# A change to a kernel

A Trainium2 kernel in Tile. Each change is traced through the code before it is run; then its result is given, and at the end why.

## The inputs

From the reference program:

~~~python
D_MODEL = 2048
BATCH = 1
SEQ = 256
DEPTH = 2
N_MIXERS = 2
BLOCK = 128
NEG_INF = -1e30
RMS_EPS = 1e-6
FOX_HEAD_DIM = 64
FOX_HEADS = D_MODEL // FOX_HEAD_DIM
FOX_WIDTH = FOX_HEADS * FOX_HEAD_DIM
FOX_IN = 4 * FOX_WIDTH + FOX_HEADS
SWA_HEAD_DIM = 64
SWA_Q_HEADS = D_MODEL // SWA_HEAD_DIM
SWA_KV_HEADS = SWA_Q_HEADS // 8
SWA_GROUP = SWA_Q_HEADS // SWA_KV_HEADS
SWA_WINDOW = 128
SWA_WIDTH = SWA_Q_HEADS * SWA_HEAD_DIM
SWA_KV_WIDTH = SWA_KV_HEADS * SWA_HEAD_DIM
SWA_IN = 2 * SWA_WIDTH + 2 * SWA_KV_WIDTH
ROPE_THETA = 500000.0
ROT_DIM = SWA_HEAD_DIM // 4
N_FOX_LAYERS = (DEPTH + 1) // 2
N_SWA_LAYERS = DEPTH // 2
kernel_name = "fox_swa_sink_interleaved_gated_hybrid"
_drawn_inputs = setup_inputs
def setup_inputs(seed: int = 0) -> dict:
    key = jax.random.key(seed)
    ks = jax.random.split(key, 10)
    x = jax.random.normal(ks[0], (BATCH, SEQ, D_MODEL), jnp.float32)
    norm_g = 1.0 + 0.02 * jax.random.normal(ks[1], (DEPTH, D_MODEL), jnp.float32)
    fox_w_in = jax.random.normal(ks[2], (N_FOX_LAYERS, D_MODEL, FOX_IN), jnp.float32) * D_MODEL ** -0.5
    fox_b_f = (jnp.linspace(1.0, 6.0, FOX_HEADS, dtype=jnp.float32)[None, :]
               + 0.1 * jax.random.normal(ks[3], (N_FOX_LAYERS, FOX_HEADS), jnp.float32))
    fox_w_out = jax.random.normal(ks[4], (N_FOX_LAYERS, FOX_WIDTH, D_MODEL), jnp.float32) * FOX_WIDTH ** -0.5
    swa_w_in = jax.random.normal(ks[5], (N_SWA_LAYERS, D_MODEL, SWA_IN), jnp.float32) * D_MODEL ** -0.5
    swa_sinks = 0.5 * jax.random.normal(ks[6], (N_SWA_LAYERS, SWA_Q_HEADS), jnp.float32)
    swa_w_out = jax.random.normal(ks[7], (N_SWA_LAYERS, SWA_WIDTH, D_MODEL), jnp.float32) * SWA_WIDTH ** -0.5
    final_g = 1.0 + 0.02 * jax.random.normal(ks[8], (D_MODEL,), jnp.float32)
    return {"x": x, "norm_g": norm_g, "fox_w_in": fox_w_in, "fox_b_f": fox_b_f,
            "fox_w_out": fox_w_out, "swa_w_in": swa_w_in, "swa_sinks": swa_sinks,
            "swa_w_out": swa_w_out, "final_g": final_g}
def setup_inputs(seed=0):
    import zlib
    import numpy as np
    out = dict(_drawn_inputs(seed))
    spreads = {}
    factors = {'norm_g': 6.62, 'swa_sinks': 60.662, 'final_g': 8.166}
    for name, (base, spread) in spreads.items():
        noise = np.random.default_rng([zlib.crc32(name.encode()), seed]).standard_normal(out[name].shape)
        drawn = base * np.exp(spread * noise) if base else spread * noise
        out[name] = __import__('jax').numpy.asarray(drawn.astype(out[name].dtype))
    for name, factor in factors.items():
        out[name] = (out[name] * factor).astype(out[name].dtype)
    return out
~~~

## The kernel

This version passes the check below. Parts that the changes do not touch are left out, as marked.

~~~python
from contextlib import ExitStack
import numpy as np
import concourse.bass as bass
import concourse.tile as tile
from concourse import mybir
from concourse.masks import make_identity
from concourse._compat import with_exitstack
F32 = mybir.dt.float32
F32R = mybir.dt.float32r
AF = mybir.ActivationFunctionType
ALU = mybir.AluOpType
AX = mybir.AxisListType
P = 128
S = 256
D = 2048
KT = D // P
H = 32
HD = 64
KVH = 4
ROT = 16
EPS = 1e-6
HP = 200
WARM = 7
V_PARTS = (1, (1, 1), 1, 2, 2, 3, 3, 2)
QK_PARTS = (1, (1, 1), 1, 2, 2, 4, 4)
NORM0 = 74
FORGET = 8
FORGOT = 22
SINK = 8
BIAS = 14
SCALE_DUE = 8
FOX_DUE = ((21, 51), (51, 82), 111)
FOX_ODD = ((21, 51), (51, 82), 118)
FOX_FIRST = ((58, 94, 14, 32), (75, 109), 125)
FOX_NEXT = ((26, 54), (56, 86), 116)
SWA_DUE = ((35, 64), (52, 80), 90)
SECOND = 10
HALVES = 2
QBUFS = 1
KBUFS = 1
WBUFS = 5
LOOK = WBUFS - 2
NEG = -1e30
LOWEST = -3.4e38
SCALE = HD ** -0.5
@with_exitstack
def trunk(
    ctx: ExitStack,
    tc: tile.TileContext,
    xt_d: bass.AP,
# ... lines 51 to 62 left out
):
    nc = tc.nc
    def mm(*args, **kw):
        tc.keep_in_program_order(nc.tensor.matmul(*args, **kw))
    def transpose(out, in_, ident):
        tc.keep_in_program_order(nc.tensor.transpose(out, in_, ident))
    cpool = ctx.enter_context(tc.tile_pool(name="const", bufs=1))
    g_sb = cpool.tile([P, 3, KT], F32, name="g_sb")
    nc.scalar.dma_start(out=g_sb, in_=g_d)
    big = ctx.enter_context(tc.tile_pool(name="big", bufs=1))
    wpool = ctx.enter_context(tc.tile_pool(name="weights", bufs=WBUFS))
    work = ctx.enter_context(tc.tile_pool(name="work", bufs=2))
    dram = ctx.enter_context(tc.tile_pool(name="dram", bufs=1, space=bass.MemoryType.DRAM))
    ps_acc = ctx.enter_context(tc.tile_pool(name="ps_acc", bufs=2, space=bass.MemoryType.PSUM))
    ps_s = ctx.enter_context(tc.tile_pool(name="ps_s", bufs=1, space=bass.MemoryType.PSUM))
    ps_t = ctx.enter_context(tc.tile_pool(name="ps_t", bufs=2, space=bass.MemoryType.PSUM))
    xs = big.tile([P, KT, 2, S], F32R, name="xs")
    ys = big.tile([P, KT, 2, S], F32R, name="ys")
    xT = big.tile([P, KT, S], F32, name="xT")
    clock = [0]
    due = {}
    def after(steps, fn):
        due.setdefault(clock[0] + max(steps, 1), []).append(fn)
    def tick():
        clock[0] += 1
        for fn in due.pop(clock[0], ()):
            with tc.high_priority(HP):
                fn()
    ones = cpool.tile([P, P], F32, name="ones")
    nc.vector.memset(ones, 1.0)
    warm = ps_s.tile([P, 2, 512], F32, tag="S", name="warm")[:, 0, :]
    for _ in range(WARM):
        mm(warm[:, 0:P], ones, ones, start=True, stop=True)
    def fill_where_not(ap, pattern, base, mult):
        return nc.gpsimd.affine_select(
            out=ap, in_=ap, compare_op=ALU.is_ge, fill=NEG, base=base,
            pattern=pattern, channel_multiplier=mult,
        )
    def inv_rms(sums, name, ps):
        for i, a in enumerate(sums):
            mm(ps[:, 0:S], ones, a, start=i == 0, stop=i == len(sums) - 1)
        v = cpool.tile([P, S], F32, tag="rms_v", name=f"v_{name}")
        nc.vector.tensor_scalar(v, ps[:, 0:S], 1.0 / D, EPS, op0=ALU.mult, op1=ALU.add)
        both = cpool.tile([P, S + 2], F32, tag="rms_r", name=f"r_{name}", bufs=2)
        r = both[:, 0:S]
        nc.scalar.activation(r, v, AF.Ln)
        nc.scalar.activation(r, r, AF.Exp, scale=-0.5)
        t = cpool.tile([P, S], F32, tag="rms_t", name=f"t_{name}")
        nc.vector.scalar_tensor_tensor(out=t, in0=r, scalar=-0.5, in1=r, op0=ALU.mult, op1=ALU.mult)
        nc.vector.tensor_mul(t, t, v)
        nc.vector.scalar_tensor_tensor(out=r, in0=t, scalar=1.5, in1=r, op0=ALU.add, op1=ALU.mult)
        for th in range(2):
            nc.vector.tensor_tensor_reduce(
                out=t[:, 0:P], in0=r[:, th * P : (th + 1) * P], in1=ident, scale=1.0, scalar=0.0,
                op0=ALU.mult, op1=ALU.add, accum_out=both[:, S + th : S + th + 1],
            )
        return both
    def split_x(kt, layer):
        g = g_sb[:, layer, kt : kt + 1]
        nc.scalar.activation(xs[:, kt, 0, :], xT[:, kt, :], AF.Copy, scale=g)
        nc.vector.scalar_tensor_tensor(
            out=xs[:, kt, 1, :], in0=xT[:, kt, :], scalar=g, in1=xs[:, kt, 0, :].bitcast(F32),
            op0=ALU.mult, op1=ALU.subtract,
        )
    class Unit:
        def __init__(self, pieces, kind, consume, n=256, acts=None, halves=True, stages=(), acc=None, apart=None):
            self.kind, self.consume, self.n, self.halves = kind, consume, n, halves
            self.stages, self.acc = stages, acc or (ps_acc, "acc")
            self.apart = apart
            self.acts = xs if acts is None else acts
            self.parts, kt = [], 0
            for src, sizes in pieces:
                off = 0
                for s in sizes:
                    self.parts.append((src, off, sum(sizes), kt, s))
                    off += s
                    kt += s
            assert kt == KT
            self.ps = [None, None]
    loaded = {}
    state = {}
    asked = set()
    def ask(unit, p, eng):
        src, off, total, _, _ = unit.parts[p]
        n = unit.n
        if off == 0 and (unit, p) not in asked:
            asked.add((unit, p))
            given = unit.stages[p] if p < len(unit.stages) else None
            if given is None:
                raw = wpool.tile([P, 1024], F32, tag="wraw", name="wraw", bufs=4)
            else:
                pool, tag, size, bufs = given
                raw = pool.tile([P, size], F32, tag=tag, name="wraw", bufs=bufs)
# ... lines 156 to 165 left out
    def load(unit, p):
        src, off, _, _, s = unit.parts[p]
# ... lines 168 to 170 left out
        w = wpool.tile([P, 2048], F32R, tag="w", name="w")
# ... lines 172 to 178 left out
    def block(unit, p, c):
        _, _, _, kt0, s = unit.parts[p]
        w, a = loaded[unit, p], unit.acts
        if p == 0 and (c == 0 or unit.apart):
            pool, tag, banks = unit.apart if c == 1 else (*unit.acc, 2)
            ps = pool.tile([P, banks, 512], F32, tag=tag, name="acc")
# ... lines 185 to 189 left out
        both, ps = unit.ps[c], unit.ps[c][:, 0:n]
        cs = slice(c * P, (c + 1) * P)
        def operands(i):
            kt = kt0 + i
            if unit.kind == "tok":
                return a[:, kt, 0, cs], a[:, kt, 1, cs], w[:, i]
            return w[:, i, 0, cs], w[:, i, 1, cs], a[:, kt]
        first, last = kt0 == 0, kt0 + s == KT
        ops = [operands(i) for i in range(s)]
        def done():
            if p < len(unit.parts) - 1:
                return
            if unit.apart:
                unit.consume(c, both)
            elif c == 1 and unit.kind == "tok":
                for i in range(2):
                    unit.consume(i, unit.ps[i])
            elif c == 1:
                unit.consume(unit.both)
        def narrow():
            for i, (_, sl, mv) in enumerate(ops):
                mm(ps, sl, mv[:, 0, :], start=False, stop=last and i == s - 1)
                if i % 2:
                    tick()
            done()
        if unit.halves:
            for i, (sh, _, mv) in enumerate(ops):
                mm(both, sh, mv.rearrange("p h n -> p (h n)"), start=first and i == 0, stop=False)
                if i % 2:
                    tick()
# ... lines 220 to 222 left out
        if n == 512:
            for i, (sh, sl, mv) in enumerate(ops):
                mm(ps, sh, mv[:, 0, :], start=first and i == 0, stop=False)
                mm(ps, sh, mv[:, 1, :], start=False, stop=False)
                tick()
                mm(ps, sl, mv[:, 0, :], start=False, stop=last and i == s - 1)
                tick()
        else:
            for i, (sh, sl, mv) in enumerate(ops):
                mm(ps, sh, mv[:, 0, :], start=first and i == 0, stop=False)
                mm(ps, sl, mv[:, 0, :], start=False, stop=False)
            for i, (sh, _, mv) in enumerate(ops):
                mm(ps, sh, mv[:, 1, :], start=False, stop=last and i == s - 1)
                tick()
        done()
        return lambda: None
    def low_half(ps):
        s = work.tile([P, 2, S], F32, tag="half", name="half", bufs=HALVES)
        nc.scalar.copy(s, ps[:, :, S : 2 * S])
        return s
    def each(row):
        return row.unsqueeze(1).to_broadcast([P, 2, S])
    def quarters(src):
        return [(src[q // 2][:, q % 2 * 4 : q % 2 * 4 + 4, :], [4]) for q in range(4)]
    def whole(src, kind, consume, **kw):
        return Unit(quarters(src), kind, consume, **kw)
    def silu(z):
        e = work.tile([P, 2, S], F32, tag="gate_e", name="gate_e", bufs=1)[:, 0 : z.shape[1], :]
        nc.scalar.activation(e, z, AF.Abs)
        nc.scalar.activation(e, e, AF.Exp, scale=-1.0)
        nc.scalar.activation(e, e, AF.Ln, bias=1.0)
        nc.vector.scalar_tensor_tensor(
            out=e, in0=z, scalar=0.0, in1=e, op0=ALU.min, op1=ALU.subtract
        )
        nc.scalar.activation(e, e, AF.Exp)
        nc.vector.tensor_mul(z, z, e)
    def gate_consumer(get_r, group):
        def consume(ps):
            g = group.gt = work.tile([P, 2, S], F32, tag="gt", name="gt", bufs=3)
            nc.vector.tensor_add(g, ps[:, :, 0:S], low_half(ps))
            nc.vector.tensor_mul(g, g, each(get_r()[:, 0:S]))
            silu(g)
        return consume
    BLK = ((slice(0, P), 0), (slice(P, 3 * P), 1))
    def exps(st, nm):
        l = work.tile([P, 2, 2], F32, tag="l", name="l")
        for hh in range(2):
            for rng, qb in BLK:
                nc.scalar.activation(
                    st[:, hh, rng], st[:, hh, rng], AF.Exp,
                    bias=nm[:, qb, hh : hh + 1], accum_out=l[:, qb, hh : hh + 1],
                )
        return l
    def normalise(st, l):
        rl = work.tile([P, 2, 2], F32, tag="rl", name="rl")
        nc.vector.reciprocal(rl, l)
        for hh in range(2):
            for rng, qb in BLK:
                nc.vector.tensor_scalar_mul(st[:, hh, rng], st[:, hh, rng], rl[:, qb, hh : hh + 1])
    def fold(st, l):
        rl = work.tile([P, 2, 2], F32, tag="rl", name="rl")
        nc.vector.reciprocal(rl, l)
        first, second, third = (st[:, :, i * P : (i + 1) * P] for i in range(3))
        for hh in range(2):
            nc.scalar.mul(first[:, hh], first[:, hh], rl[:, 0, hh : hh + 1])
        nc.vector.tensor_add(second, second, third)
        for hh in range(2):
            nc.scalar.mul(second[:, hh], second[:, hh], rl[:, 1, hh : hh + 1])
    TOP, BOTTOM = slice(0, HD), slice(HD, P)
    def stack_q(t):
        q2 = work.tile([P, 2, 2, S], F32R, tag="q2", name="q2", bufs=QBUFS)
        for hh, (w, other) in enumerate(((TOP, BOTTOM), (BOTTOM, TOP))):
            nc.scalar.copy(q2[w, :, hh, :], t[w])
            nc.vector.tensor_sub(q2[other, :, hh, :], t[w], q2[w, :, hh, :].bitcast(F32))
        return [q2[:, j] for j in range(2)]
    class Pair:
        def __init__(self, j, operands, scale, soft, prepare):
            self.j, self.operands, self.scale, self.soft = j, operands, scale, soft
            self.prepare = prepare
        def early(self):
            self.bias = self.prepare()
        def product(self, out, hh, qb, keys):
            q2, kk = self.operands()
            mm(out, q2[:, hh, qb * P : (qb + 1) * P], kk[hh][:, :, 0:keys], start=True, stop=True)
        def reduce(self, high, hh, rng, qb):
            st = self.st[:, hh, rng]
            nc.vector.tensor_tensor_reduce(
                out=st, in0=high, in1=st, scale=self.scale, scalar=LOWEST,
                op0=ALU.add, op1=ALU.max, accum_out=self.mx[:, qb, hh : hh + 1],
            )
        def s(self):
            self.st = work.tile([P, 2, 3 * P], F32, tag="st", name="st")
            self.mx = work.tile([P, 2, 2], F32, tag="mx", name="mx")
            rng, qb = BLK[1]
            ps = ps_s.tile([P, 2, 512], F32, tag="S", name="ps_s")
            for hh in range(2):
                self.product(ps[:, hh], hh, qb, S)
            nc.vector.tensor_add(self.st[:, :, rng], ps[:, :, S:], self.bias[:, :, rng])
            for hh in range(2):
                self.reduce(ps[:, hh, 0:S], hh, rng, qb)
            after(self.second, self.s_first)
        def s_first(self):
            rng, qb = BLK[0]
            ps = ps_s.tile([P, 2, 512], F32, tag="S", name="ps_s")[:, 0, :]
            ps = ps.rearrange("p (h a k) -> p h a k", h=2, k=P)
            for hh in range(2):
                self.product(ps[:, hh], hh, qb, P)
            nc.vector.tensor_add(self.st[:, :, rng], ps[:, :, 1, :], self.bias[:, :, rng])
            for hh in range(2):
                self.reduce(ps[:, hh, 0, :], hh, rng, qb)
            self.soft(self.st, self.mx)
        def t(self, hh, group):
            pt = ps_t.tile([P, 512], F32, tag="T", name="pt")
            for b in range(3):
                transpose(pt[:, b * P : (b + 1) * P], self.st[:, hh, b * P : (b + 1) * P], ident)
            nc.scalar.copy(group.new_pts(self.j, hh)[:, hh, self.j, :], pt[:, 0 : 3 * P])
        def later(self, group, s, t, second=SECOND, bias=BIAS):
            self.second = second
            after(s - bias, self.early)
            after(s, self.s)
            after(t, lambda: self.t(0, group))
            after(t + 4, lambda: self.t(1, group))
    class JointPair(Pair):
        def s(self):
            self.st = work.tile([P, 2, 3 * P], F32, tag="st", name="st")
            self.mx = work.tile([P, 2, 2], F32, tag="mx", name="mx")
            ps = ps_s.tile([P, 2, 512], F32, tag="S", name="ps_s2")
            first = ps[:, :, S:].rearrange("p h (a k) -> p h a k", k=P)
            q2, kk = self.operands()
            for hh in range(2):
                self.product(first[:, hh], hh, 0, P)
            for hh in range(2):
                for part in range(2):
                    mm(
                        ps[:, hh, 0:S], q2[:, hh, P : 2 * P], kk[hh][:, part, :],
                        start=part == 0, stop=part == 1,
                    )
            (rng0, _), (rng1, _) = BLK
            nc.vector.tensor_add(self.st[:, :, rng0], first[:, :, 1, :], self.bias[:, :, rng0])
            for hh in range(2):
                self.reduce(first[:, hh, 0, :], hh, rng0, 0)
            for hh in range(2):
                nc.vector.tensor_tensor_reduce(
                    out=self.st[:, hh, rng1], in0=ps[:, hh, 0:S], in1=self.bias[:, hh, rng1],
                    scale=self.scale, scalar=LOWEST, op0=ALU.add, op1=ALU.max,
                    accum_out=self.mx[:, 1, hh : hh + 1],
                )
            self.soft(self.st, self.mx)
        def later(self, group, s, t):
            after(s, self.s)
            after(t, lambda: self.both_t(group))
        def both_t(self, group):
            pt = ps_t.tile([P, 512], F32, tag="T", name="pt_w")
            pt = pt.rearrange("p (h b k) -> p h b k", h=2, b=2)
            for hh in range(2):
                for b in range(2):
                    transpose(pt[:, hh, b, :], self.st[:, hh, b * P : (b + 1) * P], ident)
            pts = group.new_pts(self.j, 0)[:, :, self.j, :]
            nc.scalar.copy(pts[:, :, 0:P], pt[:, :, 0, :])
            nc.vector.tensor_mul(
                pts[:, :, P:].rearrange("p h (b k) -> p h b k", b=2),
                pt[:, :, 1, :].unsqueeze(2).to_broadcast([P, 2, 2, P]),
                apart.unsqueeze(1).to_broadcast([P, 2, 2, P]),
            )
    class Group:
        pts_home = work, "pts"
        def new_pts(self, j, hh):
            if j == hh == 0:
                pool, tag = self.pts_home
                self.pts = pool.tile([P, 2, 2, 3 * P], F32, tag=tag, name="pts", bufs=1)
            return self.pts
        def attend(self, kt, due, together, same):
            self.kt = kt
            for j, steps in enumerate(due[0:2]):
                self.pair(j).later(self, *steps)
            if together:
                after(due[2], lambda: self.values(together, same))
        def values(self, together, same):
            psys = []
            for G in together:
                psy = ps_t.tile([P, 512], F32, tag="T", name="psy")
                psys.append(psy)
                for js in [slice(0, 2)] if same else [slice(j, j + 1) for j in range(2)]:
                    for hh in range(2):
                        o = psy[hh * HD : (hh + 1) * HD, :].rearrange("p (j n) -> p j n", j=2)[:, js, :]
                        p = G.pts[:, hh, js, :]
                        v = [G.v_of(js.start, b, hh) for b in range(2)]
                        mm(o, v[0], p[:, :, 0:S], start=True, stop=False)
                        mm(o[:, :, P:S], v[1], p[:, :, S : 3 * P], start=False, stop=True)
            for G, psy in zip(together, psys):
                y = G.gt
                out = ys[:, G.kt : G.kt + 2]
                nc.vector.tensor_mul(y, psy.rearrange("p (j n) -> p j n", j=2), y)
                nc.scalar.copy(out[:, :, 0, :], y)
                nc.vector.tensor_sub(out[:, :, 1, :], y, out[:, :, 0, :].bitcast(F32))
    fox_scope = tc.tile_pool(name="fox", bufs=2)
    fox = fox_scope.__enter__()
    r0 = lambda: state["r0"]
    negc_d = dram.tile([H, 3 * P], F32, name="negc_d")
    cq = fox.tile([P, 2, H], F32, name="cq", bufs=1)
    once = fox.tile([P, 2, 3 * P], F32, tag="bc", name="once").rearrange("p a b -> p (a b)")
    ones_row, z, a = (once[0:H, i * S : (i + 1) * S] for i in range(3))
    nc.gpsimd.memset(ones_row, 1.0)
    def forget(zt):
        pt = ps_t.tile([P, 512], F32, tag="T", name="pt_z")
        for th in range(2):
            transpose(pt[0:H, th * P : (th + 1) * P], zt[:, th, :], ident)
        nc.vector.tensor_scalar_add(z, pt[0:H, 0:S], bf_sb)
        nc.scalar.activation(a, z, AF.Abs)
        nc.scalar.activation(a, a, AF.Exp, scale=-1.0)
        nc.scalar.activation(a, a, AF.Ln, bias=1.0)
        nc.vector.scalar_tensor_tensor(out=z, in0=z, scalar=0.0, in1=a, op0=ALU.min, op1=ALU.subtract)
        c = fox.tile([H, S], F32, name="c", bufs=1)
        nc.vector.tensor_tensor_scan(c, ones_row, z, 0.0, op0=ALU.mult, op1=ALU.add)
        nc.vector.tensor_scalar_mul(a, c, -1.0)
        nc.gpsimd.dma_start(out=negc_d[:, 0:P], in_=a[:, 0:P])
        nc.gpsimd.dma_start(out=negc_d[:, P : 3 * P], in_=a)
        def back():
            pt = ps_t.tile([P, 512], F32, tag="T", name="pt_c")
            for th in range(2):
                transpose(pt[:, th * H : (th + 1) * H], c[:, th * P : (th + 1) * P], ident[0:H, 0:H])
            state["forgot"] = True
            nc.vector.tensor_copy(cq, pt[:, 0 : 2 * H].rearrange("p (t h) -> p t h", t=2))
        after(FORGOT, back)
    def scaled(out, ps, scale):
        nc.scalar.activation(out, ps[:, 0:256], AF.Copy, scale=scale)
        nc.vector.scalar_tensor_tensor(
            out=out, in0=ps[:, 256:512], scalar=scale, in1=out, op0=ALU.mult, op1=ALU.add
        )
    class FoxGroup(Group):
        def __init__(self, g):
            self.g = g
        def q(self, ps):
            t = fox.tile([P, 2, S], F32, tag="q", name="q", bufs=1)
            nc.vector.tensor_add(t, ps[:, :, 0:S], low_half(ps))
            nc.vector.tensor_mul(t, t, each(state["r08"][:, 0:S]))
            self.qT = stack_q(t)
        def k(self, ps):
            t = fox.tile([P, 2, S], F32, tag="k", name="k", bufs=1)
            nc.vector.tensor_add(t, ps[:, :, 0:S], low_half(ps))
            nc.vector.tensor_mul(t, t, each(r0()[:, 0:S]))
            kk = self.kT = fox.tile([P, 2, 2, 2, S], F32R, tag="kk", name="kk", bufs=KBUFS)
            for hh, (w, other) in enumerate(((TOP, BOTTOM), (BOTTOM, TOP))):
                nc.scalar.copy(kk[w, :, hh, 0, :], t[w])
                nc.scalar.copy(kk[other, :, hh, 0, :], t[w])
                high = kk[w, :, hh, 0, :].bitcast(F32)
                nc.vector.tensor_sub(kk[w, :, hh, 1, :], t[w], high)
                nc.vector.tensor_sub(kk[other, :, hh, 1, :], t[w], high)
            due = (FOX_FIRST, FOX_NEXT, FOX_DUE, FOX_ODD)[min(self.g, 2 + self.g % 2)] if self.g < 7 else FOX_DUE
            alone = self.g in (0, 7)
            if self.g % 2 and not alone:
                self.pts_home = fox, "pts_odd"
            mates = (self,) if alone else () if self.g % 2 else (groups[self.g - 1], self)
            self.attend(2 * self.g, due, mates, False)
        def v_pair(self, other):
            def consume(c, ps):
                if c == 0:
                    self.vt = fox.tile([P, 2, 512], F32, tag="vg", name="vg", bufs=1)
                    self.vg, other.vg = [None, None], [None, None]
                nc.scalar.mul(self.vt[:, c, :], ps, r0()[:, S + c : S + c + 1])
                self.vg[c], other.vg[c] = (self.vt[:, c, i * 256 : (i + 1) * 256] for i in range(2))
            return consume
        def v(self, c, ps):
            if c == 0:
                self.vt = fox.tile([P, 2, 512], F32, tag="vg", name="vg", bufs=1)
                self.vg = [None, None]
            vg = self.vg[c] = self.vt[:, c, 0:256]
            if self.g > 0:
                scaled(vg, ps, r0()[:, S + c : S + c + 1])
                return
            r = r0()[:, S + c : S + c + 1]
            nc.scalar.mul(self.vt[:, c, 0 : 256 + H], ps[:, 0 : 256 + H], r)
            if c == 1:
                zt = self.vt[:, :, 256 : 256 + H]
                after(FORGET, lambda: forget(zt))
        def pair(self, j):
            h0 = 4 * self.g + 2 * j
            def bias():
                assert "forgot" in state
                bc = fox.tile([P, 2, 3 * P], F32, tag="bc", name="bc")
                nc.gpsimd.dma_start(out=bc, in_=negc_d[h0 : h0 + 2, :].partition_broadcast(P))
                for hh in range(2):
                    diagonal = bc[:, hh, :].rearrange("p (b k) -> p b k", k=P)[:, 0:3:2, :]
                    filled = fill_where_not(diagonal, [[0, 2], [-1, P]], 0, 1)
                if h0 == SINK:
                    with tc.issue_after(filled.ins):
                        nc.gpsimd.dma_start(out=state["sink"], in_=sink_d.partition_broadcast(P))
                return bc
            def soft(st, mx):
                c2 = cq[:, :, h0 : h0 + 2]
                nc.vector.tensor_add(mx, mx, c2)
                nc.vector.tensor_sub(mx, c2, mx)
                normalise(st, exps(st, mx))
            def operands():
                return self.qT[j], (self.kT[:, j, 0], self.kT[:, j, 1])
            return Pair(j, operands, 1.0, soft, bias)
        def v_of(self, j, b, hh):
            return self.vg[b][:, (2 * j + hh) * HD : (2 * j + hh + 1) * HD]
    def cut(source, sizes):
        sizes = [list(n) if isinstance(n, tuple) else [n] for n in sizes]
        ends = np.cumsum([sum(n) for n in sizes]).tolist()
        return [(source(b - sum(n), b), n) for b, n in zip(ends, sizes)]
    units = []
    groups = [FoxGroup(g) for g in range(8)]
    for g, G in enumerate(groups):
# ... lines 528 to 549 left out
        G.units = [uq, uk, ug]
# ... lines 551 to 561 left out
        def consumer(u):
            def consume(ps):
                x = xT[:, 2 * u : 2 * u + 2, :]
                nc.vector.tensor_add(x, low_half(ps), x)
                nc.vector.tensor_add(x, ps[:, :, 0:S], x)
                for c in range(2):
                    done(2 * u + c)
            return consume
        first = [
            whole(src[u], "wgt", consumer(u), acts=ys, acc=(ps_s, "S") if u == 2 else None)
            for u in range(3)
        ]
        return first + [whole(src[u], "wgt", consumer(u), acts=ys) for u in range(3, 8)]
    def square_into(sums, m):
        s = work.tile([P, 2, S], F32, tag="half", name="sq", bufs=HALVES)[:, 0, :]
        nc.scalar.activation(s, xT[:, m, :], AF.Square)
        if m == 0:
            acc = cpool.tile([P, S], F32, tag="ssq", name="acc", bufs=2)
            sums.append(acc)
            nc.gpsimd.tensor_copy(acc, s)
        else:
            nc.gpsimd.tensor_add(sums[0], sums[0], s)
    sums1, sums2 = [], []
    swa = None
    def to_layer1(m):
        split_x(m, 1)
        square_into(sums1, m)
        if m == KT - 1:
            def norm():
                nonlocal swa
                fox_scope.__exit__(None, None, None)
                swa = ctx.enter_context(tc.tile_pool(name="swa", bufs=2))
                state["r1"] = r = inv_rms(
                    sums1, "n1", ps_s.tile([P, 2, 512], F32, tag="S", name="ps_n1")[:, 0, :]
                )
                rope = swa.tile([P, 2, S], F32, name="rope_c", bufs=1)
                nc.sync.dma_start(out=rope, in_=rope_d)
                nc.vector.tensor_mul(rope, rope, r[:, 0:S].unsqueeze(1).to_broadcast([P, 2, S]))
                state["rr"] = rope
                after(20, tail_residual)
            after(19, norm)
    FM = KT - 2
    tail = {}
    def tail_residual():
        pt = ps_t.tile([P, 512], F32, tag="T", name="pt_r")
        for th in range(2):
            for j in range(2):
                o = (2 * th + j) * P
                transpose(pt[:, o : o + P], xT[:, FM + j, th * P : (th + 1) * P], ident)
        tail["x"] = swa.tile([P, 2, 2 * P], F32, name="tail_x", bufs=1)
        nc.scalar.copy(tail["x"], pt.rearrange("p (t f) -> p t f", t=2))
    def to_end(m):
        square_into(sums2, m)
        nc.scalar.mul(xT[:, m, :], xT[:, m, :], g_sb[:, 2, m : m + 1])
        if m == FM - 1:
            tail["g"] = work.tile([P, 2, S], F32, tag="gate_e", name="tail_g", bufs=1)[:, 0, :]
            nc.sync.dma_start(out=tail["g"], in_=tail_g_d.partition_broadcast(P))
            def columns():
                ps = ps_s.tile([P, 2, 512], F32, tag="S", name="ps_cols")[:, 0, :]
                for th in range(2):
                    mm(
                        ps[:, th : th + 1], sums2[0][:, th * P : (th + 1) * P], ones[:, 0:1],
                        start=True, stop=True,
                    )
                tail["ss"] = work.tile([P, 2], F32, tag="mx", name="tail_ss")
                nc.vector.tensor_scalar(
                    tail["ss"], ps[:, 0:2], 1.0 / D, EPS, op0=ALU.mult, op1=ALU.add
                )
            after(16, columns)
    def finish(th, ps):
        t = slice(th * P, (th + 1) * P)
        x = tail["x"][:, th, :]
        nc.vector.tensor_add(x, ps[:, 0 : 2 * P], x)
        rest = work.tile([P, 2, 3 * P], F32, tag="st", name="rest").rearrange("p a b -> p (a b)")
        xg, sq = rest[:, 0:S], rest[:, S : 2 * S]
        ss, v, r, w = (work.tile([P, 1], F32, tag=f"tail{i}", name=f"tail{i}") for i in range(4))
        nc.vector.tensor_tensor_reduce(
            out=sq, in0=x, in1=x, scale=1.0, scalar=0.0, op0=ALU.mult, op1=ALU.add, accum_out=ss
        )
        nc.vector.tensor_scalar(
            v, ss, 1.0 / D, tail["ss"][:, th : th + 1], op0=ALU.mult, op1=ALU.add
        )
        nc.scalar.activation(r, ss, AF.Ln, scale=1.0 / D, bias=tail["ss"][:, th : th + 1])
        nc.scalar.activation(r, r, AF.Exp, scale=-0.5)
        nc.vector.scalar_tensor_tensor(out=w, in0=r, scalar=-0.5, in1=r, op0=ALU.mult, op1=ALU.mult)
        nc.vector.tensor_scalar(w, w, v, 1.5, op0=ALU.mult, op1=ALU.add)
        nc.vector.tensor_mul(r, r, w)
        nc.vector.tensor_mul(xg, x, tail["g"])
        def scale():
            rows = ps_s.tile([P, 2, 512], F32, tag="S", name="rows")[:, 0, :]
            mm(rows[:, 0:P], r.to_broadcast([P, P]), ident, start=True, stop=True)
            nc.scalar.mul(xg, xg, r)
            nc.scalar.dma_start(out=tail_d[th], in_=xg)
            scaled = wpool.tile([P, 2048], F32, tag="w", name="scaled")
            scaled = scaled[:, 0 : FM * P].rearrange("p (m t) -> p m t", t=P)
            m0 = 0
            for i, n in enumerate((2, 4, 4, 4)):
                m1 = m0 + n
                nc.vector.tensor_mul(
                    scaled[:, m0:m1, :], xT[:, m0:m1, t],
                    rows[:, 0:P].unsqueeze(1).to_broadcast([P, n, P]),
                )
                eng = (nc.sync, nc.scalar)[i % 2]
                eng.dma_start(out=out_d[th, :, m0:m1, :], in_=scaled[:, m0:m1, :])
                m0 = m1
        if th == 0:
            after(SCALE_DUE, scale)
        else:
            scale()
    fox_units = units
    first_out = out_units(fox_out_d, to_layer1)
    r1 = lambda: state["r1"]
    hr = ROT // 2
    PARTNER = [i ^ hr if i < ROT else i for i in range(32)]
    def rotate(ps):
        rr = state["rr"]
        t = swa.tile([P, 2, S], F32, tag="rot_t", name="rot_t", bufs=1)
        nc.vector.tensor_add(t, ps[:, :, 0:S], low_half(ps))
        u = swa.tile([P, 2, S], F32, tag="rot", name="rot", bufs=1)
        nc.vector.stream_shuffle(
            u.rearrange("p c s -> p (c s)"), t.rearrange("p c s -> p (c s)"), PARTNER
        )
        nc.vector.tensor_mul(t, t, each(rr[:, 0, :]))
        nc.vector.tensor_mul(u, u, each(rr[:, 1, :]))
        return t, u
    def swa_k(ps):
        kk = state["kk"] = swa.tile([P, KVH, 2, S], F32R, name="kk", bufs=1)
        t, u = rotate(ps)
        for c in range(2):
            ks = work.tile([P, 2, S], F32, tag="gt", name="ks", bufs=3)
            nc.vector.tensor_add(ks[TOP, 0, :], t[TOP, c], u[TOP, c])
            nc.vector.tensor_add(ks[BOTTOM, 1, :], t[BOTTOM, c], u[BOTTOM, c])
            nc.scalar.copy(ks[BOTTOM, 0, :], ks[TOP, 0, :])
            nc.scalar.copy(ks[TOP, 1, :], ks[BOTTOM, 1, :])
            out = kk[:, 2 * c : 2 * c + 2]
            nc.scalar.copy(out[:, :, 0, :], ks)
            nc.vector.tensor_sub(out[:, :, 1, :], ks, out[:, :, 0, :].bitcast(F32))
    def swa_v(c, ps):
        if c == 0:
            state["vs"] = swa.tile([P, 2, 256], F32, name="vs", bufs=1)
        scaled(state["vs"][:, c, :], ps, r1()[:, S + c : S + c + 1])
    class SwaGroup(Group):
        def __init__(self, u):
            self.u = u
        def q(self, ps):
            if self.u % 2:
                self.pts_home = swa, "pts_odd"
            t, u = rotate(ps)
            nc.vector.tensor_add(t, t, u)
            self.qT = stack_q(t)
            self.attend(2 * self.u, SWA_DUE, (self.other, self) if self.u % 2 else (), True)
        def pair(self, j):
            h0 = 4 * self.u + 2 * j
            kv = self.u // 2
            def soft(st, mx):
                sk = sink[:, h0 : h0 + 2].unsqueeze(1).to_broadcast([P, 2, 2])
                nc.vector.tensor_tensor(out=mx, in0=mx, in1=sk, op=ALU.max)
                nc.vector.tensor_scalar_mul(mx, mx, -1.0)
                es = work.tile([P, 2, 2], F32, tag="es", name="es")
                nc.vector.tensor_add(es, mx, sk)
                nc.scalar.activation(es, es, AF.Exp)
                l = exps(st, mx)
                nc.vector.tensor_add(l, l, es)
                fold(st, l)
            def operands():
                kk = state["kk"][:, kv]
                return self.qT[j], (kk, kk)
            pair = JointPair(j, operands, SCALE, soft, None)
            pair.bias = smask.unsqueeze(1).to_broadcast([P, 2, 3 * P])
            return pair
        def v_of(self, j, b, hh):
            kv = self.u // 2
            return state["vs"][:, b, kv * HD : (kv + 1) * HD]
    swa_units = [whole(swa_in_d[8], "wgt", swa_k), whole(swa_in_d[9], "tok", swa_v)]
    swa_groups = [SwaGroup(u) for u in range(8)]
    for u, G in enumerate(swa_groups):
        G.other = swa_groups[u - u % 2]
        swa_units.append(whole(swa_in_d[u], "wgt", G.q))
        swa_units.append(whole(swa_in_d[10 + u], "wgt", gate_consumer(r1, G)))
    last_out = out_units(swa_out_d, to_end)
    last_out[7] = whole(
        swa_out_d[7], "tok", finish, acts=ys, halves=False, apart=(ps_acc, "acc", 2)
    )
    XP = [(0, 1), (1, 3), (3, 4), (4, 6), (6, 8), (8, 12), (12, 16)]
    PLAN = (
# ... lines 747 to 749 left out
    def load_x(q):
        a, b = XP[q]
        eng = nc.scalar if q == 1 else nc.sync
        eng.dma_start(out=xT[:, a:b, :], in_=xt_d[:, a:b, :])
    ssq0 = work.tile([P, 2, S], F32, tag="gate_e", name="ssq0", bufs=1)
    def square_x(j):
        x2 = xT[:, 2 * j : 2 * j + 2, :]
        if j == 0:
            nc.scalar.activation(ssq0, x2, AF.Square)
            return
        sq = work.tile([P, 2, S], F32, tag="gt", name="sq", bufs=3)
        nc.scalar.activation(sq, x2, AF.Square)
        nc.vector.tensor_add(ssq0, ssq0, sq)
        if j == 7:
            nc.vector.tensor_add(ssq0[:, 0, :], ssq0[:, 0, :], ssq0[:, 1, :])
    def norm0():
        state["r0"] = r = inv_rms(
            [ssq0[:, 0, :]], "n0", ps_t.tile([P, 512], F32, tag="T", name="ps_n0")
        )
        r08 = cpool.tile([P, S], F32, name="r08")
        nc.vector.tensor_scalar_mul(r08, r[:, 0:S], SCALE)
        state["r08"] = r08
    def in_turn(units):
        return [(u, p) for u in units for p in range(len(u.parts))]
    def out_stream(units):
        early = [(u, p) for u in units[0:3] for p in range(3)] + [(u, 3) for u in units[0:3]]
        return early + in_turn(units[3:])
# ... lines 777 to 784 left out
    def fetch(upto):
        while fetched[0] < min(upto, len(stream)):
            load(*stream[fetched[0]])
            fetched[0] += 1
    nc.scalar.preload_act_table_set("natural_log_exp_and_others")
    after(NORM0, norm0)
    for what, n in ((step[0], int(step[1:])) for step in PLAN.split()):
        if what == "x":
# ... lines 793 to 795 left out
        elif what == "l":
            with tc.issue_after(state["split"].ins):
                split_x(n, 0)
        elif what == "q":
            with tc.issue_after(state["split"].ins):
                square_x(n)
        else:
            fetch(n)
    bf_sb = cpool.tile([H, 1], F32, name="bf_sb")
    nc.gpsimd.dma_start(out=bf_sb, in_=bf_d)
    ident = cpool.tile([P, P], F32, name="ident")
    make_identity(nc, ident)
    smask = cpool.tile([P, 3 * P], F32, name="smask")
    nc.gpsimd.memset(smask, 0.0)
    fill_where_not(smask[:, 0:P], [[-1, P]], 0, 1)
    fill_where_not(smask[:, P : 2 * P], [[1, P]], -1, -1)
    fill_where_not(smask[:, 2 * P : 3 * P], [[-1, P]], 0, 1)
    apart = cpool.tile([P, 2, P], F32, name="apart")
    nc.gpsimd.memset(apart, 1.0)
    for b, (base, pattern, mult) in enumerate(((-1, -1, 1), (0, 1, -1))):
        nc.gpsimd.affine_select(
            out=apart[:, b, :], in_=apart[:, b, :], compare_op=ALU.is_ge, fill=0.0, base=base,
            pattern=[[pattern, P]], channel_multiplier=mult,
        )
    sink = cpool.tile([P, H], F32, name="sink")
    state["sink"] = sink
    paired = fox_units[fox_units.index(groups[2].units[0]):] + first_out[3:] + last_out[3:7]
    paired += swa_units
    paired = {u for u in paired if u.halves}
    prev, held = None, []
    for i, (u, p) in enumerate(stream):
        if u in paired:
            if p % 2 == 0:
                if prev is not None:
                    block(*prev, 1)()
                    prev = None
                fetch(i + WBUFS)
            held += [block(u, p, c) for c in range(2)]
            if p % 2:
                for k, narrow in enumerate(held):
                    narrow()
                    if k == 1:
                        fetch(i + WBUFS)
                held = []
            continue
        fetch(i + 1 + LOOK)
        if u is last_out[7]:
            if p == 0 and prev is not None:
                block(*prev, 1)()
            block(u, p, 0)()
            continue
        block(u, p, 0)()
        if prev is not None:
            block(*prev, 1)()
        prev = (u, p)
    for p in range(len(last_out[7].parts)):
        block(last_out[7], p, 1)()
def _units(w, n, per):
    k, cols = w.shape
    w = w.reshape(k // P // per, per, P, cols // n, n)
    return np.ascontiguousarray(w.transpose(3, 0, 2, 1, 4))
def _rope():
    half = ROT // 2
    inv = (np.float32(500000.0) ** (-np.arange(half, dtype=np.float32) / np.float32(half))).astype(np.float32)
    ang = inv[:, None] * np.arange(S, dtype=np.float32)[None, :]
    cos, sin = np.cos(ang), np.sin(ang)
    t = np.zeros((2, 2, HD, S), np.float32)
    t[0] = 1.0
    t[0, :, :half], t[0, :, half:ROT] = cos, cos
    t[1, :, :half], t[1, :, half:ROT] = -sin, sin
    return np.ascontiguousarray(t.reshape(2, P, S).transpose(1, 0, 2))
def _layout(x, norm_g, fox_w_in, fox_b_f, fox_w_out, swa_w_in, swa_sinks, swa_w_out, final_g):
# ... lines 868 to 871 left out
    xt = x[0].T.reshape(KT, P, S).transpose(1, 0, 2)
    g = np.concatenate([norm_g, final_g[None]], 0).reshape(3, KT, P).transpose(2, 0, 1)
    fox = _units(win[:, : 4 * D], 256, 8)
    vf = np.concatenate([win[:, 2 * D : 2 * D + 256], win[:, 4 * D :]], 1).reshape(KT, P, 256 + H)
# ... lines 876 to 888 left out
def kernel(**inputs):
# ... lines 890 to 895 left out
    for name, a in _layout(**inputs).items():
        arrays[f"in_{name}_dram"] = a
        args.append(nc.dram_tensor(f"in_{name}_dram", a.shape, _mybir.dt.from_np(a.dtype), kind="ExternalInput").ap())
    for i, shape in enumerate(((2, P, KT - 2, P), (2, P, 2 * P))):
        args.append(nc.dram_tensor(f"out_{i}_dram", shape, F32, kind="ExternalOutput").ap())
# ... lines 901 to 907 left out
~~~

## The check

Each version is built for the chip and then run in the instruction-level simulator with its race detector on. The run must end, and the outputs must be finite and agree with the reference within bounds. A version can fail by a data race, a semaphore race, a deadlock, NaN or inf, wrong values, a read of memory that it has not written, or a refusal by the build. The simulator fills memory that was never written with NaN and refuses most reads of bytes that still belong to an earlier tile. Tile gives a tile its slot at its first write; tiles of one tag take their slots in the order in which the code first writes them, while other ready work may be reordered; a deadlock over slots is found when the kernel is built. The race detector takes semaphore waits and drains, with what follows from them, as order. Queue order serves between TensorE's matmuls and transposes, except in the row-tile case below; on another engine it does not order a compute instruction's write after an earlier compute instruction's read, whatever the distance. It also counts as data races, when nothing orders them, two engines on one PSUM bank and 32-partition quadrant, reads included; two matmuls from different row tiles of one tiling mode into one bank and quadrant; and two Pool instructions in which different Q7 cores both read or both write the same 16 partitions, the cores being counted from each operand's start partition. A wait on an engine's compute instruction covers its earlier compute instructions. Most reads of SBUF or PSUM bytes last written under another tensor's name are refused, padding included.

## Change 1, to the kernel above

~~~diff
--- before.py
+++ after.py
@@ -279,15 +279,12 @@
         for hh in range(2):
             for rng, qb in BLK:
                 nc.vector.tensor_scalar_mul(st[:, hh, rng], st[:, hh, rng], rl[:, qb, hh : hh + 1])
-    def fold(st, l):
+    def normalise_rows(st, l):
         rl = work.tile([P, 2, 2], F32, tag="rl", name="rl")
         nc.vector.reciprocal(rl, l)
-        first, second, third = (st[:, :, i * P : (i + 1) * P] for i in range(3))
         for hh in range(2):
-            nc.scalar.mul(first[:, hh], first[:, hh], rl[:, 0, hh : hh + 1])
-        nc.vector.tensor_add(second, second, third)
-        for hh in range(2):
-            nc.scalar.mul(second[:, hh], second[:, hh], rl[:, 1, hh : hh + 1])
+            for rng, qb in BLK:
+                nc.scalar.mul(st[:, hh, rng], st[:, hh, rng], rl[:, qb, hh : hh + 1])
     TOP, BOTTOM = slice(0, HD), slice(HD, P)
     def stack_q(t):
         q2 = work.tile([P, 2, 2, S], F32R, tag="q2", name="q2", bufs=QBUFS)
@@ -372,17 +369,9 @@
             after(s, self.s)
             after(t, lambda: self.both_t(group))
         def both_t(self, group):
-            pt = ps_t.tile([P, 512], F32, tag="T", name="pt_w")
-            pt = pt.rearrange("p (h b k) -> p h b k", h=2, b=2)
-            for hh in range(2):
-                for b in range(2):
-                    transpose(pt[:, hh, b, :], self.st[:, hh, b * P : (b + 1) * P], ident)
-            pts = group.new_pts(self.j, 0)[:, :, self.j, :]
-            nc.scalar.copy(pts[:, :, 0:P], pt[:, :, 0, :])
-            nc.vector.tensor_mul(
-                pts[:, :, P:].rearrange("p h (b k) -> p h b k", b=2),
-                pt[:, :, 1, :].unsqueeze(2).to_broadcast([P, 2, 2, P]),
-                apart.unsqueeze(1).to_broadcast([P, 2, 2, P]),
+            turned = group.new_pts(self.j, 0)[:, group.u % 2 * 2 + self.j]
+            nc.vector.transpose(
+                turned.rearrange("p h k -> p (h k)"), self.st.rearrange("p h k -> p (h k)")
             )
     class Group:
         pts_home = work, "pts"
@@ -410,11 +399,12 @@
                         mm(o, v[0], p[:, :, 0:S], start=True, stop=False)
                         mm(o[:, :, P:S], v[1], p[:, :, S : 3 * P], start=False, stop=True)
             for G, psy in zip(together, psys):
-                y = G.gt
-                out = ys[:, G.kt : G.kt + 2]
-                nc.vector.tensor_mul(y, psy.rearrange("p (j n) -> p j n", j=2), y)
-                nc.scalar.copy(out[:, :, 0, :], y)
-                nc.vector.tensor_sub(out[:, :, 1, :], y, out[:, :, 0, :].bitcast(F32))
+                nc.vector.tensor_mul(G.gt, psy.rearrange("p (j n) -> p j n", j=2), G.gt)
+                self.spread(G)
+        def spread(self, G):
+            y, out = G.gt, ys[:, G.kt : G.kt + 2]
+            nc.scalar.copy(out[:, :, 0, :], y)
+            nc.vector.tensor_sub(out[:, :, 1, :], y, out[:, :, 0, :].bitcast(F32))
     fox_scope = tc.tile_pool(name="fox", bufs=2)
     fox = fox_scope.__enter__()
     r0 = lambda: state["r0"]
@@ -700,12 +690,22 @@
         if c == 0:
             state["vs"] = swa.tile([P, 2, 256], F32, name="vs", bufs=1)
         scaled(state["vs"][:, c, :], ps, r1()[:, S + c : S + c + 1])
+        if c == 1:
+            nc.gpsimd.dma_start(out=vs_d.rearrange("(c p) n -> p c n", c=2), in_=state["vs"])
+            most = work.tile([P, 6, 256], F32, tag="pts", name="vr", bufs=1)
+            rest = swa.tile([P, 2, 256], F32, name="vr_rest", bufs=1)
+            state["vr"] = [most[:, k] for k in range(6)] + [rest[:, k] for k in range(2)]
+            blocks = vs_d.rearrange("(k i) n -> i k n", i=B)
+            for a in range(NB):
+                rows = slice(a * B, (a + 1) * B)
+                nc.gpsimd.dma_start(out=most[rows], in_=blocks[:, 0:6])
+                nc.gpsimd.dma_start(out=rest[rows], in_=blocks[:, 6:8])
+    B, NB = 32, P // 32
+    vs_d = dram.tile([S, 256], F32, name="vs_d")
     class SwaGroup(Group):
         def __init__(self, u):
             self.u = u
         def q(self, ps):
-            if self.u % 2:
-                self.pts_home = swa, "pts_odd"
             t, u = rotate(ps)
             nc.vector.tensor_add(t, t, u)
             self.qT = stack_q(t)
@@ -722,16 +722,51 @@
                 nc.scalar.activation(es, es, AF.Exp)
                 l = exps(st, mx)
                 nc.vector.tensor_add(l, l, es)
-                fold(st, l)
+                normalise_rows(st, l)
             def operands():
                 kk = state["kk"][:, kv]
                 return self.qT[j], (kk, kk)
             pair = JointPair(j, operands, SCALE, soft, None)
             pair.bias = smask.unsqueeze(1).to_broadcast([P, 2, 3 * P])
             return pair
-        def v_of(self, j, b, hh):
+        def new_pts(self, j, hh):
+            if j == self.u % 2 == 0:
+                self.pts = swa.tile([P, 4, 2, 3 * P], F32, tag="turned", name="turned", bufs=1)
+            return self.other.pts
+        def values(self, together, same):
             kv = self.u // 2
-            return state["vs"][:, b, kv * HD : (kv + 1) * HD]
+            turned, vr = self.other.pts, state["vr"]
+            pair = ps_s.tile([P, 2, 512], F32, tag="S", name="psy_s")
+            banks = [pair[:, 0], pair[:, 1]] + [ps_t.tile([P, 512], F32, tag="T", name="psy") for _ in range(2)]
+            wanted = [
+                [[(0, k) for k in range(a + 1)], [(1, k) for k in range(a, NB + a + 1)]] for a in range(NB)
+            ]
+            wanted = [
+                [(qb, k, k == ks[0][1], k == ks[-1][1]) for ks in two for qb, k in ks] for two in wanted
+            ]
+            for i in range(max(map(len, wanted))):
+                for a in range(NB):
+                    if i >= len(wanted[a]):
+                        continue
+                    qb, k, first, last = wanted[a][i]
+                    rows = slice(a * B, (a + 1) * B)
+                    for hh in range(2):
+                        out = banks[a][hh * HD : (hh + 1) * HD, 0 : 2 * S]
+                        out = out[:, 0 : 8 * B].rearrange("p (n b i) -> p n b i", n=4, b=2)[:, :, qb, :]
+                        o = qb * P + k * B
+                        mm(
+                            out, vr[k][rows, kv * HD : (kv + 1) * HD], turned[rows, :, hh, o : o + B],
+                            start=first, stop=last, skip_group_check=True, tile_position=(a * B, hh * HD),
+                        )
+            for g, G in enumerate(together):
+                y = G.gt.rearrange("p j (b a i) -> p a (j b) i", b=2, a=NB)
+                mine = slice(g * 4 * B, (g + 1) * 4 * B)
+                both = pair[:, :, mine].rearrange("p a (m i) -> p a m i", i=B)
+                nc.vector.tensor_mul(y[:, 0:2], both, y[:, 0:2])
+                for a in range(2, NB):
+                    one = banks[a][:, mine].rearrange("p (m i) -> p m i", i=B)
+                    nc.vector.tensor_mul(y[:, a], one, y[:, a])
+                self.spread(G)
     swa_units = [whole(swa_in_d[8], "wgt", swa_k), whole(swa_in_d[9], "tok", swa_v)]
     swa_groups = [SwaGroup(u) for u in range(8)]
     for u, G in enumerate(swa_groups):
@@ -810,13 +845,6 @@
     fill_where_not(smask[:, 0:P], [[-1, P]], 0, 1)
     fill_where_not(smask[:, P : 2 * P], [[1, P]], -1, -1)
     fill_where_not(smask[:, 2 * P : 3 * P], [[-1, P]], 0, 1)
-    apart = cpool.tile([P, 2, P], F32, name="apart")
-    nc.gpsimd.memset(apart, 1.0)
-    for b, (base, pattern, mult) in enumerate(((-1, -1, 1), (0, 1, -1))):
-        nc.gpsimd.affine_select(
-            out=apart[:, b, :], in_=apart[:, b, :], compare_op=ALU.is_ge, fill=0.0, base=base,
-            pattern=[[pattern, P]], channel_multiplier=mult,
-        )
     sink = cpool.tile([P, H], F32, name="sink")
     state["sink"] = sink
     paired = fox_units[fox_units.index(groups[2].units[0]):] + first_out[3:] + last_out[3:7]
~~~

### Trace

1. The diff, hunk by hunk.
   - `fold` becomes `normalise_rows`. All three key blocks of `st` [128, 2, 384] are scaled on ScalarE by `rl`, and the add of the third block is gone.
   - `both_t` drops the PE transpose, tag "T" and `apart`. It now does `nc.vector.transpose` of `st` into `turned[:, n]`, with n = `group.u % 2 * 2 + self.j`.
   - `Group.values` moves its last two lines into `spread`.
   - `swa_v` stores `vs` to DRAM tile `vs_d` and reloads it into `most` (work tag "pts") and `rest` (swa), four copies at partitions 0, 32, 64 and 96.
   - `SwaGroup` drops "pts_odd" and gets its own `new_pts` (tag "turned", bufs 1) and `values`. The latter uses one "S" tile of ps_s and two "T" tiles of ps_t, with 32-row matmuls.
   - `apart` is removed.

2. Transposed layout. VectorE transposes only 32x32 blocks, as the Trainium skill's VectorE page says. So `turned[32a+i, n, hh, 32c+j] = st[32a+j, hh, 32c+i]`. Columns 0..127 are block-0 keys for qb 0, and columns 128..383 are keys 0..255 for qb 1. The matmul reads `turned[rows, :, hh, o : o + B]` with `o = qb * P + k * B`, giving key 32k+i on the partition and query 32a+j on the free axis. The stationary `vr[k][rows, ...]` must hold key 32k+i at partition 32a+i. `"(k i) n -> i k n"` with i=32 loads exactly that for each a, and `vs_d` was written as `(c p) n`, key 128c+p. The indices agree.

3. Key range. For a=0, qb 0 takes k=0 and qb 1 takes k=0..4. For a=3, qb 0 takes k=0..3 and qb 1 takes k=3..7. A qb-1 query 128+32a+j sees keys 32a+j+1 .. 128+32a+j, which lie in blocks a..a+4. Skipped blocks have weight zero through `smask`. Closed.

4. PSUM bits. Could the qb-1 `start` spoil qb 0? It clears bits over the bank x quadrants. For each a and hh, though, `wanted[a]` lists every qb-0 entry before qb 1, so group qb 0 is finished and its data stay. The hh halves use quadrants 0-1 and 2-3. Row tiles a=0..3 go to `pair[:, 0]`, `pair[:, 1]` and two separate "T" banks, so no bank is shared by two row tiles inside the call. Closed by `banks[a]`.

5. Readback. `mine` = g*128..g*128+127 covers n=2g and 2g+1 with b and i. In `gt`, j has stride 256 and b stride 128, so `(j b)` merges to stride 128, count 4. `both` and `y[:, 0:2]` are both [128, 2, 4, 32]. Each VectorE multiply has one PSUM input. Closed.

6. Space, since the swa pool grows.
   - big 81920, weights 57344.
   - work: half 4096, gate_e 2048, gt 6144, q2 4096, st 6144, pts 6144, small tags about 512, total 29184.
   - const about 10144 without `apart`.
   - swa: rope, rot_t, rot, vs, tail_x and vr_rest at 2048 each, kk 8192, turned 12288, total 32768.
   - Sum 211360 against about 212,800 usable (about 208 KiB). It fits by about 1.5 KB on the printed tiles. `most` is 6*256*4 = 6144 bytes, the old pts size.

7. `turned` has one slot. It is first written by `both_t` 64 ticks after q of an even group. The pair's values run 90 ticks after the odd group's q. The next even q comes 64 ticks after that odd q, and its `both_t` another 64 later, at 128. 90 precedes 128, so the reads are coded before the next tile's first write. Closed.

8. Who else holds tag "S"? ps_s has `bufs=1`. `JointPair.s`, `inv_rms` and `columns` write and read their tile within one call, so they only queue. One exception that bears on the last group is in `out_units`: `acc=(ps_s, "S") if u == 2 else None`. `last_out[2]` therefore accumulates in "S" from its part 0 to its part 3. Does the new `values` of the last group fall inside that interval?

9. Count ticks. A 4-part wgt unit with s=4 and halves ticks at i=1 and 3 in the wide loop and again in `narrow`, so 4 ticks per (part, c) and 32 per unit. Let q of group 7 be consumed at t0, in the last held `narrow`. `swa_units` then holds only gate 7, up to t0+32. `out_stream` orders u0 p0..2, u1 p0..2, u2 p0..2, then the three p3 parts. The assembly of `stream` and eight lines of `block` are left out; the count uses the printed order builders and the loops' own ticks. These units are not paired, so each turn runs `block(u, p, 0)` and then the previous part's c=1:
   - u0p0 c0: 32 to 36.
   - u0p1 and u0p2 turns: to 44 and 52.
   - u1p0, u1p1 and u1p2 turns: to 60, 68 and 76.
   - u2p0 c0: starts at 76 and first writes the "S" tile.
   - u2p0's turn ends at 84, u2p1's at 92, u2p2's at 100.
   - u0p3 starts at 100, then u1p3 and u2p3.

10. `SWA_DUE = ((35, 64), (52, 80), 90)`. The score tiles use "S" at 35 and 52, before 76. `values` for groups 6 and 7 runs at t0+90, during u2p1's turn. In the old code it took only "T", and both were free. Now `pair = ps_s.tile(... tag="S" ...)` is first written at 90, while `last_out[2]` holds the only slot.

11. Can that slot be freed? Its release waits for `consumer(2)`, which runs in `done()` only at p=3, c=1. Those matmuls come after the `values` matmuls in the code, and `mm` wraps every matmul in `tc.keep_in_program_order`, so the PE cannot reach them first. They also read `ys` kt 12..15, which `spread` of groups 6 and 7 writes from `values`. So `values` waits for "S", "S" waits for u2 p3, and u2 p3 waits for `values`. Tags are written in code order, so the pair tile cannot be given the slot ahead of `last_out[2]`.

12. Could the hidden lines shift this? u2's interval runs from 76 past 100, and 90 sits well inside. The same model puts u0p3, the first reader of kt 12..15, at 100, after values at 90, so it fits the original numbers. Earlier odd groups are followed by more q and gate units, and no long "S" holder is open at their tick 90. Only the last pair meets the cycle.

13. Remaining places: the "T" tiles are released by VectorE reads in the same call, and `tail_residual` runs long before. The `vs_d` store and reloads have Tile's dependencies.

14. Ranking: arithmetic, layout, bits and the printed space total close. The slot cycle over ps_s "S" between `last_out[2]` and the last `SwaGroup.values` holds on every schedule. It should be found when the kernel is built, as a deadlock.

Verdict before the run: it deadlocks (chance of passing: 6 in 100).

### Result

The version deadlocked.

~~~text
DeadlockException: Deadlock detected!
Tile w_7668 (needed by I-7669, InstTensorCopy from kernel.py::176) is waiting for a slot of tag 'w' (without tag= or offset=, a tile's tag is its name) of pool 'weights' (bufs=5); all of that tag's slots are held by w_7486, w_7508, w_7530, w_7551, w_7574.
Tile psy_s_7589 (needed by I-7592, InstMatmult from kernel.py::66) is waiting for a slot of tag 'S' of pool 'ps_s' (bufs=1); all of that tag's slots are held by acc_7554.
Tile wraw_7795 (needed by I-7796, InstDMACopy from kernel.py::164) is waiting for a slot of tag 'wraw' (without tag= or offset=, a tile's tag is its name) of pool 'weights' (bufs=4); all of that tag's slots are held by wraw_7666, wraw_7687, wraw_7708, wraw_7742.
If the tiles on a line above must be live at the same time, raise bufs= for their tag or give some of them another tag.
  line 929, in kernel: with _tile.TileContext(nc) as tc:
~~~

## Trying a fix

Steps 8 to 11 found this. `psy_s_7589` is the `pair` tile of the last `values`, and `acc_7554`, holding the one "S" slot, is `last_out[2]`. A repair must code that `values` before step 9's tick 76; delaying `last_out[2]` would bring p3 reads before `ys` is written.

~~~diff
--- before.py
+++ after.py
@@ -35,4 +35,5 @@
 FOX_NEXT = ((26, 54), (56, 86), 116)
 SWA_DUE = ((35, 64), (52, 80), 90)
+SWA_LAST = ((35, 64), (52, 68), 72)
 SECOND = 10
 HALVES = 2
@@ -710,5 +711,6 @@
             nc.vector.tensor_add(t, t, u)
             self.qT = stack_q(t)
-            self.attend(2 * self.u, SWA_DUE, (self.other, self) if self.u % 2 else (), True)
+            due = SWA_LAST if self.u == 7 else SWA_DUE
+            self.attend(2 * self.u, due, (self.other, self) if self.u % 2 else (), True)
         def pair(self, j):
             h0 = 4 * self.u + 2 * j
~~~

Group 7 now codes its score tiles at 35 and 52, its turns at 64 and 68, and `values` at 72, after the gate at 32 and before `last_out[2]` writes "S" at 76. VectorE reads then free the slot without any later unit. The margin is four ticks and rests on the count. No tile is added. The row-tiled matmuls, the block transposes and the values have not been simulated yet, so a hidden second fault is the larger risk. Chance of passing: 79 in 100.

The patched version passed the check.

The pass shows that coding the `values` of group 7 18 ticks sooner opens the slot cycle, and that no second fault showed in the simulator; it prints no ticks, and the patched version was not run on a chip. The try's "A repair must code" is too strict: a last `values` that took no "S" tile would also break this cycle. The patch cures the fault and keeps the whole change. It gives up distance in group 7: the second turn is coded 12 ticks sooner and `values` 18 sooner, with less other PE work between. The exact four-tick margin rests partly on left-out lines.

## Why change 1 failed

By the check's rule, tiles of one tag are first written in the order in which the code writes them. The holder of a one-slot tag therefore has to be released by work that does not depend on a later tile of that tag. Before the change the last `values` took only "T", so its 90 could lie inside the interval in which `last_out[2]` keeps "S" through `acc=(ps_s, "S") if u == 2 else None`.

On a chip. The build stops while the instructions are being ordered, so no program exists and nothing reaches a chip.

The trace in hindsight. The forecast was right. Steps 9 to 11 decided it, and the message names the same tag and an acc holder. The space sum of step 6 recounts to 211360 of about 212,800. Step 9 rests partly on left-out stream and `block` lines, as it says. The message settles step 12's doubt whether they take `values` out of the interval. The patched version keeps the transposed layout, key ranges and reload unchanged, which supports steps 2 to 5 in the simulator.

To carry over. When a change makes a deferred step take a tile from a tag whose slots may all be held, in SBUF or PSUM, list every tile that keeps a slot of that tag across ticks and place the step's tick against its interval, the last group included. Then check whether the holder's own finish needs that step's output or is kept behind the step in program order.
